# A change to a kernel

A Trainium2 kernel in Tile for eight cores. Each change is traced through the code before it is run; then its result is given, and at the end why.

## The inputs

From the reference program:

~~~python
D_MODEL = 1024
BATCH = 1
SEQ = 256
DEPTH = 2
N_MIXERS = 2
N_A_LAYERS = (DEPTH + 1) // 2
N_B_LAYERS = DEPTH // 2
HGRN_EXPAND = 128
HGRN_HEADS = D_MODEL // HGRN_EXPAND
HGRN_FDIM = HGRN_HEADS * HGRN_EXPAND
HGRN_IDIM = D_MODEL // HGRN_HEADS
HGRN_CHUNK = 64
ATTN_HEADS = 8
ATTN_HEAD_DIM = D_MODEL // ATTN_HEADS
MOBA_BLOCK = 256
MOBA_TOPK = 3
MOBA_QCHUNK = 32
REL_BUCKETS = 32
REL_MAX_DISTANCE = 1024
D_FF = -(-(8 * D_MODEL) // (3 * 256)) * 256
RMS_EPS = 1e-6
kernel_name = "hgrn2_moba_interleaved_hybrid"
_drawn_inputs = setup_float32
def setup_float32(seed: int = 0) -> dict:
    key = jax.random.key(0)
    ks = jax.random.split(key, 14)
    nrm = lambda k, shape, fan_in: jax.random.normal(k, shape, jnp.float32) * (fan_in ** -0.5)
    gain = lambda k, shape: 1.0 + 0.02 * jax.random.normal(k, shape, jnp.float32)
    return {
        "x": jax.random.normal(ks[0], (BATCH, SEQ, D_MODEL), jnp.float32),
        "norm_mix": gain(ks[1], (DEPTH, D_MODEL)),
        "norm_ffn": gain(ks[2], (DEPTH, D_MODEL)),
        "hgrn_w_in": nrm(ks[3], (N_A_LAYERS, D_MODEL, 2 * HGRN_FDIM + 2 * D_MODEL), D_MODEL),
        "hgrn_lb_logits": 1.0 + 0.1 * jax.random.normal(ks[4], (N_A_LAYERS + 1, HGRN_FDIM), jnp.float32),
        "hgrn_out_norm": gain(ks[5], (N_A_LAYERS, D_MODEL)),
        "hgrn_w_out": nrm(ks[6], (N_A_LAYERS, D_MODEL, D_MODEL), D_MODEL),
        "moba_w_in": nrm(ks[7], (N_B_LAYERS, D_MODEL, 3 * D_MODEL), D_MODEL),
        "moba_w_out": nrm(ks[8], (N_B_LAYERS, D_MODEL, D_MODEL), D_MODEL),
        "rel_bias_table": 0.5 * jax.random.normal(ks[9], (REL_BUCKETS, ATTN_HEADS), jnp.float32),
        "ffn_w13": nrm(ks[10], (DEPTH, D_MODEL, 2 * D_FF), D_MODEL),
        "ffn_w2": nrm(ks[11], (DEPTH, D_FF, D_MODEL), D_FF),
        "final_norm": gain(ks[12], (D_MODEL,)),
    }
def setup_float32(seed=0):
    import zlib
    import numpy as np
    out = dict(_drawn_inputs(seed))
    spreads = {}
    factors = {'norm_mix': 3.82,
     'norm_ffn': 2.915,
     'hgrn_lb_logits': 6.041,
     'hgrn_out_norm': 4.554,
     'final_norm': 2.883}
    for name, (base, spread) in spreads.items():
        noise = np.random.default_rng([zlib.crc32(name.encode()), seed]).standard_normal(out[name].shape)
        drawn = base * np.exp(spread * noise) if base else spread * noise
        out[name] = __import__('jax').numpy.asarray(drawn.astype(out[name].dtype))
    for name, factor in factors.items():
        out[name] = (out[name] * factor).astype(out[name].dtype)
    return out
def setup_inputs():
    return {k: jnp.asarray(v).astype(jnp.bfloat16) for k, v in setup_float32(0).items()}
~~~

## The kernel

This version passes the check below.

~~~python
import numpy as np
import ml_dtypes
import concourse.bass as bass
from concourse import mybir
from concourse.masks import make_identity
AXES = ("core_a", "core_b", "hbm")
BF = mybir.dt.bfloat16
F32 = mybir.dt.float32
F16 = mybir.dt.float16
ET = mybir.EngineType
AF = mybir.ActivationFunctionType
ALU = mybir.AluOpType
AX = mybir.AxisListType
EPS = 1e-6
GROUPS = [list(range(8))]
BUCKET_STARTS = list(range(17)) + [21, 27, 35, 46, 59, 77, 99, 128, 166, 216]
def input_shard_spec():
    return {
        "hgrn_lb_logits": (None, AXES),
        "hgrn_out_norm": (None, AXES),
        "hgrn_w_out": (None, None, AXES),
        "moba_w_out": (None, None, AXES),
        "rel_bias_table": (None, AXES),
        "ffn_w2": (None, AXES, None),
        "final_norm": (AXES,),
    }
LEVELS = (16, 8, 4, 2, 1, 32, 64)
def _level_mats():
    p = np.arange(128)[:, None]
    t = np.arange(128)[None, :]
    u = p <= t
    decay = []
    for hs in LEVELS:
        mid = (t // (2 * hs)) * (2 * hs) + hs
        decay.append(u != (p < mid))
    decay += [~u, u]
    blk = p // 32 == np.arange(4)[None, :]
    q, j = p % 32, np.arange(32)[None, :]
    masks = [q == j]
    for hs in LEVELS[:5]:
        start = (j // (2 * hs)) * (2 * hs)
        masks.append((j >= start + hs) & (q < start + hs) & (q >= start))
    return np.concatenate(decay, axis=1), blk, np.concatenate(masks, axis=1)
def _buckets():
    hot = np.zeros((33, 384), np.float32)
    for j in range(383):
        dist = j - 127
        if dist < 0:
            hot[32, j] = -1e30
        else:
            b = max(i for i, s in enumerate(BUCKET_STARTS) if s <= dist)
            hot[b, j] = 1.0
    return hot
def kernel(tc, ins, outs):
    nc = tc.nc
    out = outs[0]
    bf = ml_dtypes.bfloat16
    decay, blk, masks = _level_mats()
    c_anti = nc.inline_tensor(np.eye(128)[::-1].astype(bf), name="c_anti")
    c_gm = nc.inline_tensor(decay.astype(bf), name="c_gm")
    c_blk = nc.inline_tensor(blk.astype(bf), name="c_blk")
    c_mask = nc.inline_tensor(masks.astype(bf), name="c_mask")
    c_hot = nc.inline_tensor(_buckets().astype(bf), name="c_hot")
    rrow = nc.dram_tensor("rrow", [1, 384], BF)
    with (
        nc.allow_low_precision(reason="16-bit activations"),
        tc.sbuf_pool(name="const", bufs=1) as cp,
        tc.sbuf_pool(name="act", bufs=2) as ap_,
        tc.psum_pool(name="ps", bufs=1) as pp,
        tc.manual_schedule(engines={ET.PE, ET.Activation, ET.DVE, ET.SP, ET.Pool}),
    ):
        held = []
        banks = [pp.tile([128, 512], F32, name=f"bank{i}") for i in range(8)]
        wps = banks.pop()
        def psum(dt=F32, hold=False):
            t = banks.pop(0)
            (held if hold else banks).append(t)
            return t[:] if dt == F32 else t[:].bitcast(dt)
        V, S, G, T = nc.vector, nc.scalar, nc.gpsimd, nc.tensor
        wz = cp.tile([128, 512], BF, name="wz")
        V.memset(wz[:], 0.0)
        def warm(n):
            for _ in range(n):
                T.matmul(wps[:], wz[:, 0:128], wz[:], start=True, stop=True)
        x = ins["x"]
        x_tok = [cp.tile([128, 1024], BF, name=f"x_tok{h}") for h in range(2)]
        ident = cp.tile([128, 128], BF, name="ident")
        rows_a = cp.tile([16, 128], BF, name="rows_a")
        rows_b = cp.tile([19, 128], BF, name="rows_b")
        lbrow = cp.tile([128, 2, 128], BF, name="lbrow")
        S.dma_start(out=rows_a[:], in_=ins["norm_mix"].rearrange("l (k p) -> (l k) p", p=128))
        nc.sync.dma_start(out=x_tok[0][:], in_=x[0, 0:128, :])
        pid = nc.sync.partition_id()
        S.dma_start(out=x_tok[1][:], in_=x[0, 128:256, :])
        blk = cp.tile([128, 4], BF, name="blk")
        lowi, lows = (cp.tile([128, 9], mybir.dt.int32, name=n) for n in ("lowi", "lows"))
        low = cp.tile([128, 9], F32, name="low")
        G.iota(lowi[:], [[0, 9]], channel_multiplier=1)
        make_identity(nc, ident[:])
        G.dma_start(out=lbrow[:], in_=ins["hgrn_lb_logits"][:, :].partition_broadcast(128))
        G.dma_start(out=blk[:], in_=c_blk[:])
        for l, hs in enumerate((128,) + LEVELS + (128,)):
            V.memset(lows[:, l:l + 1], hs.bit_length() - 1)
        V.tensor_tensor(lowi[:], lowi[:], lows[:], ALU.logical_shift_right)
        V.tensor_scalar(lowi[:], lowi[:], 1, None, ALU.bitwise_and)
        V.tensor_scalar(low[:], lowi[:], 1.0, None, ALU.subtract)
        S.preload_act_table_set("natural_log_exp_and_others")
        win = cp.tile([128, 4, 8, 128], BF, name="win")
        wv = ins["hgrn_w_in"][0].rearrange("(k p) (j c) -> p k j c", p=128, j=4)
        def load_win(j):
            nc.sync.dma_start(out=win[:, j], in_=wv[:, :, j, bass.ds(pid * 128, 128)])
        load_win(1)
        load_win(0)
        gm = cp.tile([128, 9, 128], BF, name="gm")
        gmv = c_gm[:].rearrange("p (l t) -> p l t", l=9)
        nc.sync.dma_start(out=gm[:, 0:5], in_=gmv[:, 0:5])
        nc.sync.dma_start(out=gm[:, 5:9], in_=gmv[:, 5:9])
        load_win(3)
        load_win(2)
        mask = cp.tile([128, 6, 32], BF, name="mask")
        nc.sync.dma_start(out=mask[:], in_=c_mask[:].rearrange("p (l t) -> p l t", l=6))
        nc.sync.dma_start(out=rows_b[0:16, :], in_=ins["norm_ffn"].rearrange("l (k p) -> (l k) p", p=128))
        nc.sync.dma_start(out=rows_b[16:17, :], in_=ins["hgrn_out_norm"][:, :])
        nc.sync.dma_start(out=rows_b[17:19, :], in_=ins["hgrn_lb_logits"][:, :])
        xo = cp.tile([128, 2, 128], BF, name="xo")
        nc.sync.dma_start(out=xo[:], in_=x[0].rearrange("(h t) c -> t h c", h=2)[:, :, bass.ds(pid * 128, 128)])
        wo = [cp.tile([128, 8, 128], BF, name=f"wo{i}") for i in range(2)]
        nc.sync.dma_start(out=wo[0][:], in_=ins["hgrn_w_out"][0].rearrange("(k p) c -> p k c", p=128))
        w13 = [cp.tile([128, 8, 2, 352], BF, name=f"w13_{i}") for i in range(2)]
        w2 = [cp.tile([128, 3, 1024], BF, name=f"w2_{i}") for i in range(2)]
        wm = cp.tile([128, 8, 3, 128], BF, name="wm")
        def load_w13(i):
            v = ins["ffn_w13"][i].rearrange("(k p) (j c) -> p k j c", p=128, j=2)
            for kk in range(4):
                for j in range(2):
                    nc.sync.dma_start(out=w13[i][:, kk * 2:kk * 2 + 2, j, :],
                                      in_=v[:, kk * 2:kk * 2 + 2, j, bass.ds(pid * 352, 352)])
        def load_w2a(i):
            nc.sync.dma_start(out=w2[i][:, 0:2, :], in_=ins["ffn_w2"][i, 0:256, :].rearrange("(a p) c -> p a c", p=128))
        def load_w2b(i):
            nc.sync.dma_start(out=w2[i][0:96, 2, :], in_=ins["ffn_w2"][i, 256:352, :])
        rel = cp.tile([33, 1], BF, name="rel")
        V.memset(rel[32:33, :], 1.0)
        hot = cp.tile([33, 384], BF, name="hot")
        nc.sync.dma_start(out=hot[:], in_=c_hot[:])
        nc.sync.dma_start(out=rel[0:32, :], in_=ins["rel_bias_table"][:, :])
        load_w13(0)
        anti = cp.tile([128, 128], BF, name="anti")
        fgain = cp.tile([128, 128], BF, name="fgain")
        ones = cp.tile([128, 1], BF, name="ones")
        V.memset(ones[:], 1.0 / 1024)
        mhalf = cp.tile([128, 1], F32, name="mhalf")
        V.memset(mhalf[:], -0.5)
        epsc = cp.tile([128, 1], F32, name="epsc")
        V.memset(epsc[:], EPS)
        identf = cp.tile([128, 128], F32, name="identf")
        V.tensor_copy(identf[:], ident[:])
        ident16 = cp.tile([128, 128], F16, name="ident16")
        V.tensor_copy(ident16[:], ident[:])
        nm = cp.tile([128, 9, 128], BF, name="nm")
        for l in range(9):
            V.tensor_scalar(nm[:, l], ident[:], low[:, l:l + 1], None, ALU.mult)
        rect = [cp.tile([128, 128], F16, name=f"rect{h}") for h in range(2)]
        for h in range(2):
            G.memset(rect[h][:], 0.0)
        pw = cp.tile([128, 1], F32, name="pw")
        G.tensor_tensor(pw[:], epsc[:], mhalf[:], ALU.pow)
        warm(6)
        xT = cp.tile([128, 8, 256], F16, name="xT")
        rsx = [cp.tile([128, 1], F32, name=f"rsx{h}") for h in range(2)]
        pst = [[psum(BF) for q in range(2)] for h in range(2)]
        cola = cp.tile([128, 16], F32, name="cola")
        for h in range(2):
            for k in range(8):
                T.transpose(pst[h][k // 4][:, (k % 4) * 128:(k % 4 + 1) * 128], x_tok[h][:, k * 128:(k + 1) * 128], ident[:])
                if h == 0 and k == 3:
                    psc = psum(BF)
                    T.transpose(psc[:, 0:16], rows_a[:], ident[0:16, 0:16])
                    V.tensor_copy(cola[:], psc[:, 0:16])
        HS = [slice(0, 128), slice(128, 256)]
        def xevac(h, q):
            V.tensor_tensor(
                xT[:, q * 4:(q + 1) * 4, HS[h]],
                pst[h][q][:, 0:512].rearrange("p (k t) -> p k t", k=4),
                cola[:, q * 4:(q + 1) * 4].unsqueeze(2).to_broadcast([128, 4, 128]), ALU.mult)
        lbd, lbu, sp, lbb = (cp.tile([128, 128], F32, name=n) for n in ("lbd", "lbu", "sp", "lbb"))
        G.tensor_tensor(lbd[:], lbrow[:, 0, :], lbrow[:, 1, :], ALU.subtract)
        G.tensor_scalar(lbd[:], lbd[:], -41.0, 40.0, ALU.max, ALU.min)
        xevac(0, 0)
        xevac(0, 1)
        junk, ss, ls = [], [], []
        for h in range(2):
            junk.append(ap_.tile([128, 1024], BF, name="junk"))
            ss.append(ap_.tile([128, 1], F32, name="ss"))
            ls.append(ap_.tile([128, 1], F32, name="ls"))
        def xsq(h):
            S.activation(junk[h][:], x_tok[h][:], AF.Square, accum_out=ss[h][:])
        def xln(h):
            S.activation(ls[h][:], ss[h][:], AF.Ln, scale=1.0 / 1024, bias=epsc[:])
        def xex(h):
            S.activation(rsx[h][:], ls[h][:], AF.Exp, scale=-0.5)
        xsq(0)
        xln(0)
        xsq(1)
        xex(0)
        S.activation(lbu[:], lbd[:], AF.Exp)
        xln(1)
        S.activation(sp[:], lbu[:], AF.Ln, bias=1.0)
        xex(1)
        G.tensor_tensor(lbd[:], lbd[:], sp[:], ALU.subtract)
        S.activation(lbb[:], lbd[:], AF.Exp)
        def rstd_of(dst, src, scale):
            tmp = ap_.tile([128, 1], F32, name="rtmp")
            V.tensor_scalar(tmp[:], src, scale, EPS, ALU.mult, ALU.add)
            G.tensor_tensor(dst, tmp[:], mhalf[:], ALU.pow)
        def row_mm(psr, col):
            T.matmul(psr, col.to_broadcast([128, 128]), identf[:], start=True, stop=True)
        def buf(name, n, dt=BF):
            return [cp.tile([128, 8, n], dt, name=f"{name}{h}") for h in range(2)]
        r_o = buf("r_o", 65, F32)
        r_h = [buf(f"r_h{i}", 128) for i in range(3)]
        r_f = [buf(f"r_f{i}", 128) for i in range(2)]
        r_a = buf("r_a", 128)
        r_out = buf("r_out", 65, F32)
        allbufs = [t[:] for b in (r_o, *r_h, *r_f, r_a, r_out) for t in b]
        with tc.collective(replica_groups=GROUPS, shared_outs=allbufs, sems=16) as cc:
            sems = list(cc.sems)
            def gather(dst, src):
                s = sems.pop(0)
                n = cc.remote_dma_broadcast_einops(dst[:], src[:], remote_sem=s, repeat="R p f -> S p R f")
                cc.wait_inc(s, n, acquire=[dst[:]])
            def a2a(dst, src):
                s = sems.pop(0)
                n = cc.remote_dma_broadcast_einops(dst[:], src[:], remote_sem=s, rearrange="R p S f -> S p R f")
                cc.wait_inc(s, n, acquire=[dst[:]])
            def gate_load(t):
                G.memset(t, 0.0)
            def tiles(nm, dt=F32):
                return [cp.tile([128, 128], dt, name=f"{nm}{h}") for h in range(2)]
            zc, ez, lez, l1, l2, n1 = (tiles(n) for n in ("zc", "ez", "lez", "l1", "l2", "n1"))
            g, nl = tiles("g", F16), tiles("nl", F16)
            psf = [psum(), psum()]
            def fproj(h):
                for k in range(8):
                    T.matmul(psf[h][:, 0:128], xT[:, k, HS[h]], win[:, 1, k, :], start=k == 0, stop=k == 7)
            def zclip(h):
                V.tensor_scalar(zc[h][:], psf[h][:, 0:128], rsx[h][:], -80.0, ALU.mult, ALU.max)
            def n1add(h):
                G.tensor_scalar(n1[h][:], zc[h][:], 87.0, None, ALU.min)
                G.tensor_tensor(n1[h][:], n1[h][:], sp[:], ALU.add)
            def nladd(h):
                G.tensor_tensor(nl[h][:], n1[h][:], l1[h][:], ALU.add)
            def lezmul(h):
                V.tensor_tensor(lez[h][:], ez[h][:], lbb[:], ALU.mult)
            def gsub(h):
                V.tensor_tensor(g[h][:], l2[h][:], l1[h][:], ALU.subtract)
            fproj(0)
            warm(2)
            xevac(1, 0)
            zclip(0)
            n1add(0)
            xevac(1, 1)
            S.activation(ez[0][:], zc[0][:], AF.Exp, scale=-1.0)
            S.activation(l1[0][:], ez[0][:], AF.Ln, bias=1.0)
            fproj(1)
            psr = psum()
            rbx = cp.tile([128, 256], F32, name="rbx")
            for h in range(2):
                row_mm(psr[:, HS[h]], rsx[h][:])
            psq = psum()
            for k in range(8):
                T.matmul(psq[:, 0:256], win[:, 0, k, :], xT[:, k, :], start=k == 0, stop=k == 7)
            nladd(0)
            lezmul(0)
            zclip(1)
            n1add(1)
            S.activation(l2[0][:], lez[0][:], AF.Ln, bias=1.0)
            S.activation(ez[1][:], zc[1][:], AF.Exp, scale=-1.0)
            gsub(0)
            lezmul(1)
            S.activation(l1[1][:], ez[1][:], AF.Ln, bias=1.0)
            S.activation(l2[1][:], lez[1][:], AF.Ln, bias=1.0)
            S.copy(rbx[:], psr[:, 0:256])
            nladd(1)
            gsub(1)
            pe_e = {}
            e = [cp.tile([128, 9, 128], F16, name=f"e{h}") for h in range(2)]
            qx = [cp.tile([128, 9, 128], F16, name=f"qx{h}") for h in range(2)]
            def expmm(h, b):
                ps = psum()
                if b < 2:
                    T.matmul(ps[:, 0:384], nl[h][:], nm[:, b * 3:b * 3 + 3], start=True, stop=False)
                    if b == 0:
                        T.matmul(ps[:, 128:384], g[h][:], gm[:, 0:2], start=False, stop=True)
                    else:
                        T.matmul(ps[:, 0:384], g[h][:], gm[:, 2:5], start=False, stop=True)
                elif h == 0:
                    T.matmul(ps[:, 0:384], nl[h][:], nm[:, 6:9], start=True, stop=False)
                    T.matmul(ps[:, 0:384], g[h][:], gm[:, 5:8], start=False, stop=True)
                else:
                    T.matmul(ps[:, 256:384], g[h][:], gm[:, 8], start=True, stop=False)
                    T.matmul(ps[:, 0:256], nl[h][:], nm[:, 6:8], start=False, stop=False)
                    T.matmul(ps[:, 0:256], g[h][:], gm[:, 5:7], start=False, stop=True)
                pe_e[h, b] = ps
            def expact(h, b):
                S.activation(e[h][:, b * 3:b * 3 + 3, :], pe_e[h, b][:, 0:384].rearrange("p (l t) -> p l t", l=3), AF.Exp)
            def sig_pre(ps, nm):
                raw = cp.tile([128, 256], F32, name=f"raw{nm}")
                V.tensor_tensor(raw[:], ps[:, 0:256], rbx[:], ALU.mult)
                c = cp.tile([128, 256], F32, name=f"clp{nm}")
                V.tensor_scalar(c[:], raw[:], -80.0, None, ALU.max)
                return raw, c
            def sig_act(c):
                for h in range(2):
                    S.activation(c[:, HS[h]], c[:, HS[h]], AF.Exp, scale=-1.0)
                for h in range(2):
                    S.activation(c[:, HS[h]], c[:, HS[h]], AF.Ln, bias=1.0)
                for h in range(2):
                    S.activation(c[:, HS[h]], c[:, HS[h]], AF.Exp, scale=-1.0)
            warm(2)
            for b in range(3):
                expmm(0, b)
            raw, sg = sig_pre(psq, "q")
            psg = psum()
            for k in range(8):
                T.matmul(psg[:, 0:256], win[:, 3, k, :], xT[:, k, :], start=k == 0, stop=k == 7)
            expact(0, 0)
            sig_act(sg)
            expact(0, 1)
            expact(0, 2)
            def qmul(h):
                V.tensor_tensor(qx[h][:, 0, :], raw[:, HS[h]], sg[:, HS[h]], ALU.mult)
            def qxmul(h):
                V.tensor_tensor(qx[h][:, 1:8 + h], e[h][:, 1:8 + h], qx[h][:, 0:1, :].to_broadcast([128, 7 + h, 128]), ALU.mult)
            qmul(0)
            qxmul(0)
            rawg, sog = sig_pre(psg, "g")
            qmul(1)
            it = cp.tile([128, 2, 128], F16, name="it")
            psi = psum()
            for h in range(2):
                for k in range(8):
                    T.matmul(psi[:, HS[h]], xT[:, k, HS[h]], win[:, 2, k, :], start=k == 0, stop=k == 7)
            for h in range(2):
                S.activation(it[:, h], psi[:, HS[h]], AF.Copy, scale=rsx[h][:])
            sig_act(sog)
            def colb_():
                psc = psum(BF)
                T.transpose(psc[:, 0:19], rows_b[:], ident[0:19, 0:19])
                c = cp.tile([128, 19], F32, name="colb")
                V.tensor_copy(c[:], psc[:, 0:19])
                return c
            R64, R32 = slice(192, 256), slice(256, 288)
            pscore = [None, None]
            pm = [cp.tile([128, 6, 32], F16, name=f"pm{h}") for h in range(2)]
            red = [cp.tile([128, 32], F16, name=f"red{h}") for h in range(2)]
            dia = [cp.tile([128, 4, 32], F16, name=f"dia{h}") for h in range(2)]
            def score(h):
                ps = pscore[h] = psum()
                for l in range(6):
                    for b in range(4):
                        bs = slice(b * 32, b * 32 + 32)
                        T.matmul(ps[bs, l * 32:l * 32 + 32], e[h][:, l, bs], qx[h][:, l, bs], start=True, stop=True,
                                 tile_position=(0, b * 32))
                T.matmul(ps[0:64, R64], e[h][:, 7, 0:64], qx[h][:, 7, 64:128], start=True, stop=True, tile_position=(0, 0))
                for b in (0, 64):
                    T.matmul(ps[b:b + 32, R32], e[h][:, 6, b:b + 32], qx[h][:, 6, b + 32:b + 64], start=True, stop=True,
                             tile_position=(0, b))
            def smask(h):
                V.tensor_tensor(pm[h][:], pscore[h][:, 0:192].rearrange("p (l t) -> p l t", l=6), mask[:], ALU.mult)
                V.tensor_reduce(red[h][:], pm[h][:].rearrange("p l t -> p t l"), AX.X, ALU.add)
                V.tensor_tensor(dia[h][:], red[h][:].unsqueeze(1).to_broadcast([128, 4, 32]),
                                blk[:].unsqueeze(2).to_broadcast([128, 4, 32]), ALU.mult)
            def srect(h):
                S.copy(rect[h][0:64, 64:128], pscore[h][0:64, R64])
                for b in (0, 64):
                    S.copy(rect[h][b:b + 32, b + 32:b + 64], pscore[h][b:b + 32, R32])
            def pv(h):
                po = psum()
                if h == 1:
                    T.matmul(po[:, 0:128], it[:, 0], sx[:], start=True, stop=False)
                T.matmul(po[:, 0:128], it[:, h], rect[h][:], start=h == 0, stop=False)
                T.matmul(po[:, 0:128], it[:, h], dia[h][:], start=False, stop=True)
                return po
            def omsg(h, po):
                tsl = slice(h * 128, (h + 1) * 128)
                o2 = ap_.tile([128, 128], BF, name="o2")
                S.activation(o2[:], po[:, 0:128], AF.Square)
                msg = ap_.tile([128, 65], F32, name="msg")
                V.scalar_tensor_tensor(msg[:, 0:64].bitcast(BF), po[:, 0:128], colb[:, 16:17], sog[:, tsl], ALU.mult, ALU.mult)
                ps1 = psum()
                T.matmul(ps1[:, 0:1], o2[:], ones[:], start=True, stop=True)
                S.copy(msg[:, 64:65], ps1[:, 0:1])
                gather(r_o[h], msg)
            def fold(w, col, ks, act_ks=()):
                for k in ks:
                    V.tensor_scalar(w[:, k].bitcast(F16), w[:, k], col[:, k:k + 1], None, ALU.mult)
                for k in act_ks:
                    S.activation(w[:, k].bitcast(F16), w[:, k], AF.Copy, scale=col[:, k:k + 1])
            def wout_mm(h):
                ps = psum()
                for k in range(8):
                    T.matmul(ps[:, 0:128], wo[0][:, k, :], r_o[h][:, k, 0:64].bitcast(BF), start=k == 0, stop=k == 7)
                return ps
            def wout_sq(h):
                ss = ap_.tile([128, 1], F32, name="ss8")
                V.tensor_reduce(ss[:], r_o[h][:, :, 64:65], AX.XY, ALU.add)
                rs = ap_.tile([128, 1], F32, name="rs1")
                S.activation(rs[:], ss[:], AF.Ln, bias=epsc[:])
                S.activation(rs[:], rs[:], AF.Exp, scale=-0.5)
                return rs
            score(0)
            smask(0)
            srect(0)
            for b in range(3):
                expmm(1, b)
            for b in range(3):
                expact(1, b)
            colb = colb_()
            po0 = pv(0)
            qxmul(1)
            omsg(0, po0)
            gate_load(w2[0][:, 0, 0:1])
            load_w2a(0)
            psx = psum()
            T.matmul(psx[:, 0:128], e[0][:, 8, :], qx[1][:, 8, :], start=True, stop=True)
            score(1)
            sx = cp.tile([128, 128], F16, name="sx")
            S.copy(sx[:], psx[:, 0:128])
            srect(1)
            smask(1)
            res = [cp.tile([128, 128], F32, name=f"res{h}") for h in range(2)]
            psx2 = psum(BF)
            for h in range(2):
                T.transpose(psx2[:, h * 128:(h + 1) * 128], xo[:, h, :], ident[:])
            for h in range(2):
                S.copy(res[h][:], psx2[:, h * 128:(h + 1) * 128])
            fold(w13[0], colb[:, 0:8], (), (0,))
            po1 = pv(1)
            pw0 = wout_mm(0)
            rs0 = wout_sq(0)
            omsg(1, po1)
            mv = ins["moba_w_in"][0].rearrange("(k p) (j c) -> p k j c", p=128, j=3)
            def load_wm(j):
                for k in range(8):
                    gate_load(wm[:, k, j, 0:1])
                nc.sync.dma_start(out=wm[:, :, j, :], in_=mv[:, :, j, bass.ds(pid * 128, 128)])
            late = []
            def flush():
                while late:
                    late.pop(0)()
            def own_update(h, ps_src, dst_gather, now=True):
                hb = ap_.tile([128, 128], BF, name="hb")
                V.tensor_tensor(hb[:], ps_src, res[h][:], ALU.add)
                gather(dst_gather, hb)
                late.append(lambda: V.tensor_tensor(res[h][:], ps_src, res[h][:], ALU.add))
                if now:
                    flush()
            def wout_row(rs):
                psr = psum()
                row_mm(psr[:, 0:128], rs[:])
                return psr
            def wout_cp(ps):
                y = ap_.tile([128, 128], F32, name="y")
                S.copy(y[:], ps[:, 0:128])
                return y
            def wout_y(h, y, psr):
                V.tensor_tensor(y[:], psr[:, 0:128], y[:], ALU.mult)
                own_update(h, y[:], r_h[0][h], False)
            rb0 = wout_row(rs0)
            y0 = wout_cp(pw0)
            fold(w13[0], colb[:, 0:8], (2,), (1,))
            warm(4)
            wout_y(0, y0, rb0)
            rs1 = wout_sq(1)
            fold(w13[0], colb[:, 0:8], (3, 4, 5, 7))
            pw1 = wout_mm(1)
            rb1 = wout_row(rs1)
            y1 = wout_cp(pw1)
            fold(w13[0], colb[:, 0:8], (), (6,))
            warm(2)
            wout_y(1, y1, rb1)
            gate_load(w2[0][0:96, 2, 0:1])
            load_w2b(0)
            for j in range(3):
                load_wm(j)
            nc.sync.dma_start(out=anti[:], in_=c_anti[:])
            nc.sync.dma_start(out=fgain[:], in_=ins["final_norm"][:].partition_broadcast(128))
            hank = cp.tile([128, 2, 128], BF, name="hank")
            def hankel():
                psb = psum()
                T.matmul(psb[0:1, 0:384], rel[:], hot[:], start=True, stop=True)
                rsb = cp.tile([1, 384], BF, name="rsb")
                S.copy(rsb[:], psb[0:1, 0:384])
                nc.sync.dma_start(out=rrow[:, :], in_=rsb[:])
                for b in range(2):
                    nc.sync.dma_start(out=hank[:, b, :], in_=bass.AP(rrow, b * 128, [[1, 128], [1, 128]]))
            def norm_sq(hT):
                sqt = ap_.tile([128, 8, 128], BF, name="sqt")
                S.activation(sqt[:, 0:4], hT[:, 0:4], AF.Square)
                V.tensor_tensor(sqt[:, 4:8], hT[:, 4:8], hT[:, 4:8], ALU.mult)
                return sqt
            def norm_rs(sqt, psn):
                for k in (4, 5, 6, 7, 0, 1, 2, 3):
                    T.matmul(psn[:, 0:1], sqt[:, k, :], ones[:], start=k == 4, stop=k == 3)
                rc = ap_.tile([128, 1], F32, name="rc")
                rstd_of(rc[:], psn[:, 0:1], 1.0)
                return rc
            def norm_row(psn, rc):
                row_mm(psn[:, 128:256], rc[:])
                rb = ap_.tile([128, 128], F32, name="rb")
                S.copy(rb[:], psn[:, 128:256])
                return rb
            class Gate:
                def __init__(self, i, h):
                    self.i, self.h, self.hT, self.ps, self.gu, self.th = i, h, r_h[2 * i][h], {}, {}, {}
                    self.hid = ap_.tile([128, 3, 128], BF, name="hid")
                def sq(self):
                    self.sqt = norm_sq(self.hT)
                def mm(self, b):
                    c = slice(b * 128, min(352, b * 128 + 128))
                    m = c.stop - c.start
                    ps = psum()
                    for j in range(2):
                        for k in range(8):
                            T.matmul(ps[0:m, j * 128:(j + 1) * 128], w13[self.i][:, k, j, c].bitcast(F16), self.hT[:, k, :],
                                     start=k == 0, stop=k == 7)
                    self.ps[b] = ps
                def rs(self):
                    self.psn = psum()
                    self.rc = norm_rs(self.sqt, self.psn)
                def row(self):
                    self.rb = norm_row(self.psn, self.rc)
                def scale(self, b):
                    ps, m = self.ps[b], 96 if b == 2 else 128
                    gu = self.gu[b] = ap_.tile([128, 2, 128], F32, name=f"gu{b}")
                    V.tensor_tensor(gu[0:m], ps[0:m, 0:256].rearrange("p (j t) -> p j t", j=2),
                                    self.rb[0:m].unsqueeze(1).to_broadcast([m, 2, 128]), ALU.mult)
                    self.th[b] = ap_.tile([128, 128], F32, name=f"th{b}")
                    S.activation(self.th[b][0:m], gu[0:m, 0], AF.Tanh, scale=0.5)
                def prod(self, b):
                    m, gu = 96 if b == 2 else 128, self.gu[b]
                    V.scalar_tensor_tensor(gu[0:m, 1], gu[0:m, 0], 0.5, gu[0:m, 1], ALU.mult, ALU.mult)
                def fin(self, b):
                    m, gu = 96 if b == 2 else 128, self.gu[b]
                    V.scalar_tensor_tensor(self.hid[0:m, b], self.th[b][0:m], 1.0, gu[0:m, 1], ALU.add, ALU.mult)
            def ffn(i, mid=None, pre=None):
                A, B = Gate(i, 0), Gate(i, 1)
                A.mm(0)
                A.sq()
                flush()
                if pre:
                    pre()
                A.rs()
                A.mm(1)
                A.row()
                A.scale(0)
                B.sq()
                A.mm(2)
                A.prod(0)
                A.scale(1)
                A.fin(0)
                A.prod(1)
                B.mm(0)
                B.rs()
                A.scale(2)
                A.fin(1)
                A.prod(2)
                A.fin(2)
                B.mm(1)
                B.row()
                B.mm(2)
                B.scale(0)
                B.scale(1)
                B.prod(0)
                B.scale(2)
                B.fin(0)
                B.prod(1)
                B.prod(2)
                B.fin(1)
                B.fin(2)
                ffn_w2(i, 0, A.hid)
                if mid:
                    mid()
                ffn_w2(i, 1, B.hid)
            def ffn_w2(i, h, hid):
                part = ap_.tile([128, 8, 128], BF, name="part")
                for q in range(4):
                    ps = psum()
                    for c in range(2):
                        cc_ = q * 2 + c
                        for b in range(3):
                            m = 96 if b == 2 else 128
                            T.matmul(ps[:, c * 128:(c + 1) * 128], w2[i][0:m, b, cc_ * 128:(cc_ + 1) * 128], hid[0:m, b, :],
                                     start=b == 0, stop=b == 2)
                    v = ps[:, 0:256].rearrange("p (c t) -> p c t", c=2)
                    S.copy(part[:, q * 2:q * 2 + 2, :], v)
                a2a(r_f[i][h], part)
            def ffn_sum(h):
                ps = psum()
                for k in range(8):
                    T.matmul(ps[:, 0:128], ident[:], r_f[0][h][:, k, :], start=k == 0, stop=k == 7)
                own_update(h, ps[:, 0:128], r_h[1][h])
            hankel()
            def pre():
                S.preload_act_table_set("exp_and_others")
            ffn(0, lambda: fold(wm, cola[:, 8:16], range(8)), pre)
            ffn_sum(0)
            warm(1)
            ffn_sum(1)
            warm(1)
            for kk in range(4):
                for j in range(2):
                    gate_load(w13[1][:, kk * 2, j, 0:1])
            load_w13(1)
            gate_load(wo[1][:, 0, 0:1])
            nc.sync.dma_start(out=wo[1][:], in_=ins["moba_w_out"][0].rearrange("(k p) c -> p k c", p=128))
            kTm = cp.tile([128, 256], BF, name="kTm")
            class Attn:
                def __init__(self, h):
                    self.h, self.hT, self.n = h, r_h[1][h], (h + 1) * 128
                    self.vm = cp.tile([128, 128], F16, name=f"vm{h}")
                def bias(self):
                    self.pl, n = psum(hold=True), self.n
                    if self.h == 1:
                        T.matmul(self.pl[:, 0:128], hank[:, 1, :], anti[:], start=True, stop=False)
                    T.matmul(self.pl[:, n - 128:n], hank[:, 0, :], anti[:], start=self.h == 0, stop=False)
                def sq(self):
                    self.sqt = norm_sq(self.hT)
                def qk_mm(self, js):
                    if 0 in js:
                        self.pqk = psum()
                    for j in js:
                        for k in range(8):
                            T.matmul(self.pqk[:, j * 128:(j + 1) * 128], wm[:, k, j].bitcast(F16), self.hT[:, k, :], start=k == 0, stop=k == 7)
                def rs(self):
                    self.psn = psum()
                    self.rc = norm_rs(self.sqt, self.psn)
                def v_mm(self):
                    self.pv = psum()
                    for k in range(8):
                        T.matmul(self.pv[:, 0:128], self.hT[:, k, :], wm[:, k, 2].bitcast(F16), start=k == 0, stop=k == 7)
                def row(self):
                    self.rb = norm_row(self.psn, self.rc)
                def qkv(self):
                    tsl = slice(self.h * 128, (self.h + 1) * 128)
                    self.qm = ap_.tile([128, 128], BF, name="qm")
                    V.scalar_tensor_tensor(self.qm[:], self.pqk[:, 0:128], 128 ** -0.5, self.rb[:], ALU.mult, ALU.mult)
                    V.tensor_tensor(kTm[:, tsl], self.pqk[:, 128:256], self.rb[:], ALU.mult)
                    S.activation(self.vm[:], self.pv[:, 0:128], AF.Copy, scale=self.rc[:])
                def scores(self):
                    n = self.n
                    if self.h == 1:
                        T.matmul(self.pl[:, 0:128], self.qm[:], kTm[:, 0:128], start=False, stop=False)
                    T.matmul(self.pl[:, n - 128:n], self.qm[:], kTm[:, n - 128:n], start=False, stop=True)
                def softmax(self):
                    n = self.n
                    mx = ap_.tile([128, 1], F32, name="mx")
                    V.reduce_max(mx[:], self.pl[:, 0:n], AX.X, negate=True)
                    self.pe = ap_.tile([128, 256], F16, name="pe")
                    self.sm = ap_.tile([128, 1], F32, name="sme")
                    S.activation(self.pe[:, 0:n], self.pl[:, 0:n], AF.Exp, bias=mx[:], accum_out=self.sm[:])
                def norm(self):
                    ri = ap_.tile([128, 1], F32, name="ri")
                    V.reciprocal(ri[:], self.sm[:])
                    self.dg = ap_.tile([128, 128], F16, name="dg")
                    V.tensor_scalar(self.dg[:], ident16[:], ri[:], None, ALU.mult)
                def trans(self):
                    self.pt = psum()
                    for b in range(self.h + 1):
                        T.matmul(self.pt[:, b * 128:(b + 1) * 128], self.pe[:, b * 128:(b + 1) * 128], self.dg[:], start=True, stop=True)
                def pcopy(self):
                    self.pts = ap_.tile([128, 256], F16, name="pts")
                    V.tensor_copy(self.pts[:, 0:self.n], self.pt[:, 0:self.n])
                def pv_mm(self, vms):
                    self.po = psum()
                    for b in range(self.h + 1):
                        T.matmul(self.po[:, 0:128], vms[b][:], self.pts[:, b * 128:(b + 1) * 128], start=b == 0, stop=b == self.h)
                def send(self):
                    om = ap_.tile([128, 128], BF, name="om")
                    V.tensor_copy(om[:], self.po[:, 0:128])
                    gather(r_a[self.h], om)
            def wout1_mm(h):
                ps = psum()
                for k in range(8):
                    T.matmul(ps[:, 0:128], wo[1][:, k, :], r_a[h][:, k, :], start=k == 0, stop=k == 7)
                return ps
            A, B = Attn(0), Attn(1)
            vms = [A.vm, B.vm]
            A.bias()
            B.bias()
            A.sq()
            A.qk_mm((0,))
            A.rs()
            A.qk_mm((1,))
            A.v_mm()
            B.sq()
            A.row()
            B.rs()
            B.qk_mm((0,))
            A.qkv()
            A.scores()
            A.softmax()
            B.row()
            B.qk_mm((1,))
            B.v_mm()
            A.norm()
            A.trans()
            B.qkv()
            B.scores()
            A.pcopy()
            A.pv_mm(vms)
            B.softmax()
            A.send()
            warm(3)
            flush()
            B.norm()
            B.trans()
            banks.extend(held)
            warm(1)
            B.pcopy()
            B.pv_mm(vms)
            pw0 = wout1_mm(0)
            B.send()
            fold(w13[1], colb[:, 8:16], (4,), (0, 1, 2, 3))
            own_update(0, pw0[:, 0:128], r_h[2][0])
            fold(w13[1], colb[:, 8:16], (5, 6, 7))
            warm(2)
            pw1 = wout1_mm(1)
            own_update(1, pw1[:, 0:128], r_h[2][1])
            warm(2)
            for t in (w2[1][:, 0, 0:1], w2[1][0:96, 2, 0:1]):
                gate_load(t)
            load_w2a(1)
            load_w2b(1)
            ffn(1)
            S.preload_act_table_set("natural_log_exp_and_others")
            for h in range(2):
                ps = psum()
                T.matmul(ps[:, 0:128], res[h][:], identf[:], start=True, stop=False)
                for k in range(8):
                    T.matmul(ps[:, 0:128], r_f[1][h][:, k, :], ident[:], start=False, stop=k == 7)
                msg = ap_.tile([128, 65], F32, name="msgf")
                junk = ap_.tile([128, 128], F32, name="junkf")
                S.activation(junk[:], ps[:, 0:128], AF.Square, accum_out=msg[:, 64:65])
                V.tensor_tensor(msg[:, 0:64].bitcast(BF), ps[:, 0:128], fgain[:], ALU.mult)
                gather(r_out[h], msg)
                if h == 0:
                    warm(1)
            rs = []
            for h in range(2):
                ss = ap_.tile([128, 1], F32, name="ss8")
                V.tensor_reduce(ss[:], r_out[h][:, :, 64:65], AX.XY, ALU.add)
                rs.append(ap_.tile([128, 1], F32, name=f"rsf{h}"))
                S.activation(rs[h][:], ss[:], AF.Ln, scale=1.0 / 1024, bias=epsc[:])
                S.activation(rs[h][:], rs[h][:], AF.Exp, scale=-0.5)
            for h in range(2):
                ot = ap_.tile([128, 8, 128], BF, name="ot")
                V.tensor_scalar(ot[:], r_out[h][:, :, 0:64].bitcast(BF), rs[h][:], None, ALU.mult)
                nc.sync.dma_start(out=out[0, h * 128:(h + 1) * 128, :], in_=ot[:])
~~~

## The check

Each version is built for the chip and then run in the instruction-level simulator with its race detector on. The run must end, and the outputs must be finite and agree with the reference within bounds. A version can fail by a data race, a semaphore race, a deadlock, NaN or inf, wrong values, a read of memory that it has not written, or a refusal by the build. The simulator fills memory that was never written with NaN and refuses most reads of bytes that still belong to an earlier tile. Tile gives a tile its slot at its first write; tiles of one tag take their slots in the order in which the code first writes them, while other ready work may be reordered; a deadlock over slots is found when the kernel is built.

## Change 1, to the kernel above

~~~diff
--- before.py
+++ after.py
@@ -165,7 +165,7 @@
             G.memset(rect[h][:], 0.0)
         pw = cp.tile([128, 1], F32, name="pw")
         G.tensor_tensor(pw[:], epsc[:], mhalf[:], ALU.pow)
-        warm(6)
+        warm(5)
         xT = cp.tile([128, 8, 256], F16, name="xT")
         rsx = [cp.tile([128, 1], F32, name=f"rsx{h}") for h in range(2)]
         pst = [[psum(BF) for q in range(2)] for h in range(2)]
@@ -208,7 +208,6 @@
         S.activation(sp[:], lbu[:], AF.Ln, bias=1.0)
         xex(1)
         G.tensor_tensor(lbd[:], lbd[:], sp[:], ALU.subtract)
-        S.activation(lbb[:], lbd[:], AF.Exp)
         def rstd_of(dst, src, scale):
             tmp = ap_.tile([128, 1], F32, name="rtmp")
             V.tensor_scalar(tmp[:], src, scale, EPS, ALU.mult, ALU.add)
@@ -246,43 +245,63 @@
             def zclip(h):
                 V.tensor_scalar(zc[h][:], psf[h][:, 0:128], rsx[h][:], -80.0, ALU.mult, ALU.max)
             def n1add(h):
-                G.tensor_scalar(n1[h][:], zc[h][:], 87.0, None, ALU.min)
-                G.tensor_tensor(n1[h][:], n1[h][:], sp[:], ALU.add)
+                V.scalar_tensor_tensor(n1[h][:], zc[h][:], 87.0, sp[:], ALU.min, ALU.add)
             def nladd(h):
                 G.tensor_tensor(nl[h][:], n1[h][:], l1[h][:], ALU.add)
             def lezmul(h):
                 V.tensor_tensor(lez[h][:], ez[h][:], lbb[:], ALU.mult)
             def gsub(h):
                 V.tensor_tensor(g[h][:], l2[h][:], l1[h][:], ALU.subtract)
+            psr = psum()
+            rbx = cp.tile([128, 256], F32, name="rbx")
+            psq = [psum(), psum()]
+            def qproj(h):
+                for k in range(8):
+                    T.matmul(psq[h][:, 0:128], win[:, 0, k, :], xT[:, k, HS[h]], start=k == 0, stop=k == 7)
+            def clip(src, nm, h, raw, c):
+                V.tensor_tensor(raw[:, HS[h]], src, rbx[:, HS[h]], ALU.mult)
+                V.tensor_scalar(c[:, HS[h]], raw[:, HS[h]], -80.0, None, ALU.max)
+            raw, sg, rawg, sog = (cp.tile([128, 256], F32, name=n) for n in ("raw", "sg", "rawg", "sog"))
+            def sig1(h):
+                S.activation(sg[:, HS[h]], sg[:, HS[h]], AF.Exp, scale=-1.0)
+            def sig2(h):
+                S.activation(sg[:, HS[h]], sg[:, HS[h]], AF.Ln, bias=1.0)
+            def sig3(h):
+                S.activation(sg[:, HS[h]], sg[:, HS[h]], AF.Exp, scale=-1.0)
             fproj(0)
-            warm(2)
+            warm(1)
+            for h in range(2):
+                row_mm(psr[:, HS[h]], rsx[h][:])
+            for k in range(4):
+                T.matmul(psf[1][:, 0:128], xT[:, k, HS[1]], win[:, 1, k, :], start=k == 0, stop=False)
+            qproj(0)
+            for k in range(4, 8):
+                T.matmul(psf[1][:, 0:128], xT[:, k, HS[1]], win[:, 1, k, :], start=False, stop=k == 7)
+            qproj(1)
             xevac(1, 0)
             zclip(0)
+            xevac(1, 1)
             n1add(0)
-            xevac(1, 1)
             S.activation(ez[0][:], zc[0][:], AF.Exp, scale=-1.0)
+            S.activation(lbb[:], lbd[:], AF.Exp)
             S.activation(l1[0][:], ez[0][:], AF.Ln, bias=1.0)
-            fproj(1)
-            psr = psum()
-            rbx = cp.tile([128, 256], F32, name="rbx")
-            for h in range(2):
-                row_mm(psr[:, HS[h]], rsx[h][:])
-            psq = psum()
-            for k in range(8):
-                T.matmul(psq[:, 0:256], win[:, 0, k, :], xT[:, k, :], start=k == 0, stop=k == 7)
             nladd(0)
             lezmul(0)
             zclip(1)
-            n1add(1)
+            S.copy(rbx[:], psr[:, 0:256])
             S.activation(l2[0][:], lez[0][:], AF.Ln, bias=1.0)
             S.activation(ez[1][:], zc[1][:], AF.Exp, scale=-1.0)
             gsub(0)
             lezmul(1)
+            n1add(1)
+            clip(psq[0][:, 0:128], "q", 0, raw, sg)
             S.activation(l1[1][:], ez[1][:], AF.Ln, bias=1.0)
+            sig1(0)
             S.activation(l2[1][:], lez[1][:], AF.Ln, bias=1.0)
-            S.copy(rbx[:], psr[:, 0:256])
+            sig2(0)
             nladd(1)
             gsub(1)
+            clip(psq[1][:, 0:128], "q", 1, raw, sg)
             pe_e = {}
             e = [cp.tile([128, 9, 128], F16, name=f"e{h}") for h in range(2)]
             qx = [cp.tile([128, 9, 128], F16, name=f"qx{h}") for h in range(2)]
@@ -304,46 +323,24 @@
                 pe_e[h, b] = ps
             def expact(h, b):
                 S.activation(e[h][:, b * 3:b * 3 + 3, :], pe_e[h, b][:, 0:384].rearrange("p (l t) -> p l t", l=3), AF.Exp)
-            def sig_pre(ps, nm):
-                raw = cp.tile([128, 256], F32, name=f"raw{nm}")
-                V.tensor_tensor(raw[:], ps[:, 0:256], rbx[:], ALU.mult)
-                c = cp.tile([128, 256], F32, name=f"clp{nm}")
-                V.tensor_scalar(c[:], raw[:], -80.0, None, ALU.max)
-                return raw, c
-            def sig_act(c):
-                for h in range(2):
-                    S.activation(c[:, HS[h]], c[:, HS[h]], AF.Exp, scale=-1.0)
-                for h in range(2):
-                    S.activation(c[:, HS[h]], c[:, HS[h]], AF.Ln, bias=1.0)
-                for h in range(2):
-                    S.activation(c[:, HS[h]], c[:, HS[h]], AF.Exp, scale=-1.0)
-            warm(2)
             for b in range(3):
                 expmm(0, b)
-            raw, sg = sig_pre(psq, "q")
+            expact(0, 0)
+            sig3(0)
+            sig1(1)
+            expact(0, 1)
+            sig2(1)
+            expact(0, 2)
+            sig3(1)
+            for b in range(3):
+                expmm(1, b)
             psg = psum()
             for k in range(8):
                 T.matmul(psg[:, 0:256], win[:, 3, k, :], xT[:, k, :], start=k == 0, stop=k == 7)
-            expact(0, 0)
-            sig_act(sg)
-            expact(0, 1)
-            expact(0, 2)
             def qmul(h):
                 V.tensor_tensor(qx[h][:, 0, :], raw[:, HS[h]], sg[:, HS[h]], ALU.mult)
-            def qxmul(h):
-                V.tensor_tensor(qx[h][:, 1:8 + h], e[h][:, 1:8 + h], qx[h][:, 0:1, :].to_broadcast([128, 7 + h, 128]), ALU.mult)
-            qmul(0)
-            qxmul(0)
-            rawg, sog = sig_pre(psg, "g")
-            qmul(1)
-            it = cp.tile([128, 2, 128], F16, name="it")
-            psi = psum()
-            for h in range(2):
-                for k in range(8):
-                    T.matmul(psi[:, HS[h]], xT[:, k, HS[h]], win[:, 2, k, :], start=k == 0, stop=k == 7)
-            for h in range(2):
-                S.activation(it[:, h], psi[:, HS[h]], AF.Copy, scale=rsx[h][:])
-            sig_act(sog)
+            def qxmul(h, lo, hi):
+                V.tensor_tensor(qx[h][:, lo:hi], e[h][:, lo:hi], qx[h][:, 0:1, :].to_broadcast([128, hi - lo, 128]), ALU.mult)
             def colb_():
                 psc = psum(BF)
                 T.transpose(psc[:, 0:19], rows_b[:], ident[0:19, 0:19])
@@ -409,17 +406,33 @@
                 S.activation(rs[:], ss[:], AF.Ln, bias=epsc[:])
                 S.activation(rs[:], rs[:], AF.Exp, scale=-0.5)
                 return rs
+            qmul(0)
+            qxmul(0, 1, 6)
+            qxmul(0, 6, 8)
+            qmul(1)
+            for h in range(2):
+                clip(psg[:, HS[h]], "g", h, rawg, sog)
             score(0)
+            it = cp.tile([128, 2, 128], F16, name="it")
+            psi = psum()
+            for h in range(2):
+                for k in range(8):
+                    T.matmul(psi[:, HS[h]], xT[:, k, HS[h]], win[:, 2, k, :], start=k == 0, stop=k == 7)
+            S.activation(sog[:], sog[:], AF.Exp, scale=-1.0)
             smask(0)
             srect(0)
-            for b in range(3):
-                expmm(1, b)
-            for b in range(3):
-                expact(1, b)
+            expact(1, 0)
+            S.activation(it[:, 0], psi[:, HS[0]], AF.Copy, scale=rsx[0][:])
+            G.tensor_scalar(sog[:], sog[:], 1.0, None, ALU.add)
+            expact(1, 1)
             colb = colb_()
+            V.reciprocal(sog[:], sog[:])
             po0 = pv(0)
-            qxmul(1)
+            S.activation(it[:, 1], psi[:, HS[1]], AF.Copy, scale=rsx[1][:])
             omsg(0, po0)
+            expact(1, 2)
+            qxmul(1, 1, 6)
+            qxmul(1, 6, 9)
             gate_load(w2[0][:, 0, 0:1])
             load_w2a(0)
             psx = psum()
~~~

### Trace

1. Hunks in order.
 - `warm(6)` becomes `warm(5)`: fewer matmuls into `wps`.
 - The `lbb` Exp leaves its old place and reappears after `ez[0]`.
 - `n1add` becomes one Vector `scalar_tensor_tensor`.
 - `psr`, `rbx` and `psq` are allocated earlier; `psq` is now two PSUM tiles. `raw`, `sg`, `rawg`, `sog` get fixed names in `cp`.
 - The block after `fproj(0)` now has the two `row_mm` calls, the `psf[1]` matmuls split 0..3 and 4..7, and `qproj(0)`, `qproj(1)`, all ahead of `xevac(1, 0)`. The call `fproj(1)` goes away.
 - `sig_pre` and `sig_act` are replaced by `clip` and `sig1..3`; `expmm(1, b)` moves up; `qxmul` takes a range.
 - The tail moves `qmul`, `it`, `sog`, `expact(1, b)` and ends the gate sigmoid with an add and a `reciprocal`.

2. `warm`: `wz` is written by `V.memset(wz[:], 0.0)` before any call, and `wps` is never popped from `banks` again. The count only affects time.

3. `lbb`: does a read precede its new write? The write `S.activation(lbb[:], lbd[:], AF.Exp)` stands after `ez[0]`, and the first reader is `lezmul(0)`, further down. `lbd` has its last write in `G.tensor_tensor(lbd[:], lbd[:], sp[:], ALU.subtract)`, before that. The new place is sound.

4. `n1add`: `V.scalar_tensor_tensor(n1[h][:], zc[h][:], 87.0, sp[:], ALU.min, ALU.add)` gives min(zc, 87) + sp, as the two GpSimd lines did. Both tensor inputs are SBUF tiles starting at partition 0, so the Trainium skill's Vector-engine warning about inputs in different quadrants is not met. `sp` is written by the Ln with `bias=1.0`, earlier. Legal and equal in value.

5. PSUM banks, by hand. `banks` holds bank0..bank6 after `wps = banks.pop()`. Without `hold`, a pop appends the bank at the back.
 - `pst[0][0]`=0, `pst[0][1]`=1, `pst[1][0]`=2, `pst[1][1]`=3, the `cola` `psc`=4, `psf`=5 and 6.
 - New: `psr`=0, `psq[0]`=1, `psq[1]`=2.
 So `psq[1]` sits in the bank of `pst[1][0]`. Whether that matters depends on where `pst[1][0]` is last read, which step 7 settles.

6. The `psf[1]` matmuls: who writes their stationary data? The line is `T.matmul(psf[1][:, 0:128], xT[:, k, HS[1]], win[:, 1, k, :], start=k == 0, stop=False)`. `HS[1]` is columns 128 to 255 of each of the eight `xT` rows.
 - `xT` is written only inside `xevac`, by `xT[:, q * 4:(q + 1) * 4, HS[h]]`.
 - Calls ahead of the matmul in the code: `xevac(0, 0)` and `xevac(0, 1)`. They write `HS[0]`, columns 0 to 127, for k 0..3 and 4..7.
 - The calls that write `HS[1]` are `xevac(1, 0)` and `xevac(1, 1)`, and the new text puts both after `qproj(1)`.
 Trip k=0 therefore reads `xT[:, 0, 128:256]` with no earlier writer; k=3 and, after `qproj(0)`, k=4 and k=7 do the same, as does `qproj(1)`.
 Could the tracked dependencies still hold the matmul back? Dependencies are taken from accesses in the order written. A matmul read that comes first makes the later `xevac(1, 0)` a write after a read, so the Vector write waits for the matmul, not the other way. The block runs under `tc.manual_schedule` with PE listed, and nothing printed turns the order around.
 Is `xT` perhaps filled otherwise? The tile comes from `cp`, `bufs=1`, under its own name, and no memset or DMA names it. The bytes are never written when the PE reads them.

7. The bank question from step 5. `qproj(1)` writes `psq[1][:, 0:128]` in fp32: bytes 0 to 511 of bank 2. After it `xevac(1, 0)` reads `pst[1][0][:, 0:512]` as bf16, bytes 0 to 1023 of bank 2. So half of the transposed second token block (k 0 and 1) is overwritten before its evacuation. PE order and the tracked reads make this an ordered overwrite rather than a race: a second fault, behind the first. In the earlier text only `psr` and one `psq` were taken, banks 0 and 1, whose `xevac` calls had gone by.

8. Does anything fail on the PE before trip k=0 of that loop? `fproj(0)` reads `HS[0]`, written. `row_mm` reads `rsx[h]`, written by `xex(0)` and `xex(1)`. `psr` takes bank 0, whose reader `xevac(0, 0)` is earlier in the code. No block there.

9. Could the build stop on a wait cycle instead? `xevac(1, 0)` waits for the matmuls on the PE, and those matmuls depend only on `win`, `xT` and free banks 6, 1 and 2. None of them waits for a later Vector instruction, so no cycle forms.

10. Remaining banks. `expmm(0, b)` take 3, 4, 5; `expmm(1, b)` take 6, 0, 1; `psg` takes 2. Their earlier readers (`xevac(1, 1)`, the `cola` copy, `zclip`, the `rbx` copy, the two `clip` calls) all stand before. Then `score(0)`=3, `psi`=4, `colb`=5, `po0`=6 after `expact(1, 0)`, `ps1`=0 after `expact(1, 1)`, `psx`=1 after `expact(1, 2)`. Each bank is read before it is taken again.

11. The sigmoid tail. `clip` bounds below at -80, so `sog` after Exp is at most e^80, about 5.5e34, finite in fp32. `G.tensor_scalar(sog[:], sog[:], 1.0, None, ALU.add)` touches SBUF only, as GpSimd must. `V.reciprocal(sog[:], sog[:])` precedes `omsg(0, po0)`, the first reader.

12. The split `qxmul`. (0, 1, 6) and (0, 6, 8) cover levels 1..7; (1, 1, 6) and (1, 6, 9) cover 1..8, with `expact(1, 2)` ahead of them. `it[:, 0]` is written before `pv(0)`, and `it[:, 1]` before `pv(1)`. These places add no fault.

13. Weighing. The certain and earliest fault is step 6: the first `psf[1]` matmul consumes 128 columns of `xT` that nothing has written, on every schedule that keeps the code's order. What the simulator holds there is its NaN fill, but the cause is the unwritten read. The overwritten bank 2 of step 7 comes after it. The forecast is a failure by a read of never-written memory, with NaN as the nearest alternative label.

Verdict before the run: it reads memory that it has not written, or goes out of bounds (chance of passing: 3 in 100).

### Result

The version read memory that it had not written, or went out of bounds.

~~~text
concourse.bass_interp.WorkerFailure: Worker process crashed during simulation: 1 (exit code 1), 2 (exit code 1), 3 (exit code 1), 4 (exit code 1), 5 (exit code 1), 6 (exit code 1), 7 (exit code 1), 8 (exit code 1)
Worker 1 raised RuntimeError: Attempt to read data for sbuf tensor xT_219 (id: 41) accessed memory that's uninitialized
(The other workers' errors are in this exception's `raised`, and on stderr.)
~~~

## Trying a fix

Step 6 found this fault: tensor xT_219 (id: 41), named by Worker 1, is the tile xT, whose columns 128 to 255 the psf[1] matmuls read before xevac(1, 0). Both evacuations must precede them, which also puts the bank 2 read of step 7 before qproj(1).

~~~diff
--- before.py
+++ after.py
@@ -271,4 +271,7 @@
             fproj(0)
             warm(1)
+            xevac(1, 0)
+            zclip(0)
+            xevac(1, 1)
             for h in range(2):
                 row_mm(psr[:, HS[h]], rsx[h][:])
@@ -279,7 +282,4 @@
                 T.matmul(psf[1][:, 0:128], xT[:, k, HS[1]], win[:, 1, k, :], start=False, stop=k == 7)
             qproj(1)
-            xevac(1, 0)
-            zclip(0)
-            xevac(1, 1)
             n1add(0)
             S.activation(ez[0][:], zc[0][:], AF.Exp, scale=-1.0)
~~~

All of xT is then written before the psf[1] matmuls and qproj(1), and pst[1][0] is read before psq[1] takes bank 2. zclip(0) needs only fproj(0) and rsx[0], so no wait cycle forms. No tile or bank is added and the bank order stays. The remaining risk is a fault in the reworked sigmoid or expmm order that the crash hid; a recount of banks 3 to 6 and 0 to 2 shows none. Chance of passing: 91 in 100.

The patched version passed the check.

The run confirms that no unwritten read or other reported fault is left; it does not test the bank 2 order alone, and nothing ran on a chip. The patch cures the fault and keeps each engine's order of instructions. "Both evacuations must precede them" is too wide: k 0..3 read only what `xevac(1, 0)` writes. `xevac(1, 1)` could also stand after `qproj(0)`, before the loop over k 4..7.

## Why change 1 failed

The rule that decides is that a read needs an earlier writer, from the check and the message. Dependencies follow the written order, so a writer placed later waits for the reader and does not feed it. Before the change, `xevac(1, 0)` and `xevac(1, 1)` stood before `fproj(1)` and the whole-width `psq` matmuls.

A chip would be harmed too (not run): the PE would stream whatever bytes lay there, and `qproj(1)` would overwrite bank 2 before it was evacuated.

The trace in hindsight. Step 6 decided it and holds. Step 9 is loose in one word: it calls bank 2 free, although by step 7 that bank still held the unevacuated transposed block; its conclusion, that no wait cycle forms, stands. The bank counts of steps 5 and 10 recount the same. The failing run does not show the overwrite of step 7, because it stopped first: `psq[1]` in bank 2 covers bytes 0 to 511 of `pst[1][0]`, k 0 and 1. Step 7 is wrong to call that half of the transposed second token block: it is half of `pst[1][0]`, which holds k 0..3, and so a quarter of the block's eight k. The patched version lacks that fault, as `xevac(1, 0)` now precedes `qproj(1)`; no run tested it apart from the first.

To carry over. When matmuls are moved earlier or split by token half, list which calls write each slice of the operand and check that each stands before its first reader. Check also that a rotating PSUM bank has been evacuated before its next tile is written.
